# A change to a kernel

A Trainium2 kernel in raw Bass for eight cores. Each change is traced through the code before it is run; then its result is given, and at the end why.

## The inputs

From the reference program:

~~~python
D_MODEL = 1024
BATCH = 2
SEQ = 8192
DEPTH = 1
GRID_W = 64
CTX_LEN = 256
HEAD_DIM = 64
N_Q_HEADS = 8
N_KV_HEADS = 2
GQA_GROUP = N_Q_HEADS // N_KV_HEADS
WINDOW = 128
BLOCK = 128
ROPE_BASE = 10000.0
ROPE_PAIRS = HEAD_DIM // 4
N_GMLP_GROUPS = 8
GMLP_GROUP_DIM = 64
GMLP_WIDTH = N_GMLP_GROUPS * GMLP_GROUP_DIM
CHUNK = 128
FFN_HIDDEN = ((8 * D_MODEL // 3 + 255) // 256) * 256
Q_W = N_Q_HEADS * HEAD_DIM
KV_W = N_KV_HEADS * HEAD_DIM
IN_SPLITS = (Q_W, Q_W + KV_W, Q_W + 2 * KV_W, Q_W + 2 * KV_W + GMLP_WIDTH,
             Q_W + 2 * KV_W + 2 * GMLP_WIDTH, Q_W + 2 * KV_W + 2 * GMLP_WIDTH + D_MODEL)
IN_W = Q_W + 2 * KV_W + 2 * GMLP_WIDTH + 2 * D_MODEL
LN_EPS = 1e-5
NEG_INF = -1e30
DEEPNORM_ALPHA = (2 * DEPTH) ** 0.25
DEEPNORM_BETA = (8 * DEPTH) ** -0.25
kernel_name = 'hybrid_window_gqa_gmlp_dit_block'
def setup_inputs(seed: int = 0) -> dict:
    key = jax.random.key(seed)
    ks = jax.random.split(key, 21)
    f32 = jnp.float32
    def nrm(k, shape, s):
        return jax.random.normal(k, shape, f32) * s
    return {
        'x': nrm(ks[0], (BATCH, SEQ, D_MODEL), 1.0),
        'c': nrm(ks[1], (BATCH, D_MODEL), 1.0),
        'ctx': nrm(ks[2], (BATCH, CTX_LEN, D_MODEL), 1.0),
        'c_ctx': nrm(ks[3], (D_MODEL,), 1.0),
        'w_ada': nrm(ks[4], (DEPTH, D_MODEL, 6 * D_MODEL), 0.5 * D_MODEL ** -0.5),
        'b_ada': nrm(ks[5], (DEPTH, 6 * D_MODEL), 0.02),
        'w_in': nrm(ks[6], (DEPTH, D_MODEL, IN_W), D_MODEL ** -0.5),
        'attn_sink': nrm(ks[7], (DEPTH, N_Q_HEADS), 0.5),
        'gmlp_ln_g': 1.0 + nrm(ks[8], (DEPTH, GMLP_WIDTH), 0.02),
        'gmlp_ln_b': nrm(ks[9], (DEPTH, GMLP_WIDTH), 0.02),
        'w_spatial': nrm(ks[10], (DEPTH, N_GMLP_GROUPS, CHUNK, CHUNK), CHUNK ** -0.5),
        'b_spatial': 1.0 + nrm(ks[11], (DEPTH, N_GMLP_GROUPS, CHUNK), 0.02),
        'w_branch_a': nrm(ks[12], (DEPTH, Q_W, D_MODEL), Q_W ** -0.5),
        'w_branch_b': nrm(ks[13], (DEPTH, GMLP_WIDTH, D_MODEL), GMLP_WIDTH ** -0.5),
        'w_out': nrm(ks[14], (DEPTH, D_MODEL, D_MODEL), DEEPNORM_BETA * D_MODEL ** -0.5),
        'ln1_g': 1.0 + nrm(ks[15], (DEPTH, D_MODEL), 0.02),
        'ln1_b': nrm(ks[16], (DEPTH, D_MODEL), 0.02),
        'w_ffn_in': nrm(ks[17], (DEPTH, D_MODEL, 2 * FFN_HIDDEN), D_MODEL ** -0.5),
        'w_ffn_out': nrm(ks[18], (DEPTH, FFN_HIDDEN, D_MODEL), DEEPNORM_BETA * FFN_HIDDEN ** -0.5),
        'ln2_g': 1.0 + nrm(ks[19], (DEPTH, D_MODEL), 0.02),
        'ln2_b': nrm(ks[20], (DEPTH, D_MODEL), 0.02),
    }
~~~

## The kernel

This version passes the check below. Parts that the changes do not touch are left out, as marked.

~~~python
import numpy as np
from contextlib import ExitStack
import concourse.bass as bass
import concourse.mybir as mybir
from concourse.bass_utils import run_bass_kernel_spmd
F32 = mybir.dt.float32
BF16 = mybir.dt.bfloat16
AF = mybir.ActivationFunctionType
ALU = mybir.AluOpType
NCORES = 8
D = 1024
T = 2048
NT = 16
TH = 2304
NTH = 18
CTX = 256
FFH = 2816
NF = 22
FG = 2
NR = NF // FG
ALPHA = 2.0 ** 0.25
EPS = 1e-5
SEQ = 8192
IN_SPLITS = (512, 640, 768, 1280, 1792, 2816, 3840)
DEBUG_STOP = None
class Sched:
    ENG = ('pe', 'act', 'dve', 'pool', 'sp')
    def __init__(self):
        self.q = {e: [] for e in self.ENG}
        self.cnt = {e: 0 for e in self.ENG}
        self.waited = {e: {} for e in self.ENG}
        self.dmacnt = {}
    def _resolve(self, eng, deps):
        ws = []
        stack = [deps]
# ... lines 36 to 44 left out
        for (p, t) in flat:
            if self.waited[eng].get(p, 0) >= t:
                continue
            self.waited[eng][p] = t
            ws.append((p, t))
        return ws
    def op(self, eng, fn, deps=(), sig=True):
        ws = self._resolve(eng, deps)
        tick = None
        if sig:
            self.cnt[eng] += 1
            tick = (eng, self.cnt[eng])
        self.q[eng].append((ws, fn, eng if sig else None, 1))
        return tick
    def dma(self, eng, fn, key, deps=()):
        ws = self._resolve(eng, deps)
        self.dmacnt[key] = self.dmacnt.get(key, 0) + 16
        self.q[eng].append((ws, fn, 'dma:' + key, 16))
        return ('dma:' + key, self.dmacnt[key])
    def barrier(self):
        ticks = [(e, c) for e, c in self.cnt.items() if c > 0]
        ticks += [('dma:' + k, c) for k, c in self.dmacnt.items()]
        for e in self.ENG:
            ws = self._resolve(e, ticks)
            if ws:
                self.q[e].append((ws, None, None, 0))
    def emit(self, nc, es):
        sems = {}
        for e in self.ENG:
            sems[e] = es.enter_context(nc.semaphore("s_" + e))
        for k in self.dmacnt:
            sems['dma:' + k] = es.enter_context(nc.semaphore("d_" + k))
        block = es.enter_context(nc.Block())
        reg = {'pe': block.tensor, 'act': block.scalar, 'dve': block.vector,
               'pool': block.gpsimd, 'sp': block.sync}
        for e in self.ENG:
            items = self.q[e]
            def body(engine, items=items):
                for (ws, fn, sigkey, inc) in items:
                    for (p, t) in ws:
                        engine.wait_ge(sems[p], t)
                    if fn is None:
                        continue
                    ins = fn(engine)
                    if sigkey is not None:
                        ins.then_inc(sems[sigkey], inc)
            reg[e](body)
class Arena:
    def __init__(self, nc, es, nbytes):
        self.t = es.enter_context(nc.sbuf_tensor("arena", [128, nbytes // 2], BF16))
        self.nbytes = nbytes
        self.top = 0
        self.marks = {}
# ... lines 98 to 115 left out
def run_pipeline(stages, n_items, hook=None):
    K = len(stages)
    for it in range(n_items + K - 1):
        for k in reversed(range(K)):
            i = it - k
            if 0 <= i < n_items:
                stages[k](i)
        if hook is not None:
            hook(it)
def build_nc(debug_stop=None):
    nc = bass.Bass("TRN2", target_bir_lowering=False)
    es = ExitStack()
    S = Sched()
    def din(name, shape):
        return nc.dram_tensor(name, list(shape), F32, kind="ExternalInput").ap()
# ... lines 131 to 157 left out
    out_d = nc.dram_tensor("out", [T, D], F32, kind="ExternalOutput").ap()
    xmid_d = nc.dram_tensor("xmid_d", [T, D], F32).ap()
    dbg = {}
    ARENA_BYTES = 212736
    A = Arena(nc, es, ARENA_BYTES)
    bank = es.enter_context(nc.psum_tensor("bank", [128, 8 * 512], F32))
    def bk(i):
        return bank[:, i * 512:(i + 1) * 512]
    def bk2(i):
        return bank[:, i * 512:(i + 2) * 512]
    def bkb(i):
        return bk(i).bitcast(BF16)
# ... lines 170 to 185 left out
    CONST_END = A.top
    RA = A.top
    hT, _, nbA = A.alloc(BF16, [8, TH])
    RB = A.top
    RB_SIZE = 64 * 1024
    A.top = RB + RB_SIZE
    RC = A.top
    RC_SIZE = 36 * 1024
    A.top = RC + RC_SIZE
    RD = A.top
    RD_SIZE = 32 * 1024
    A.top = RD + RD_SIZE
    RE = A.top
    RE_SIZE = ARENA_BYTES - RE
    assert RE_SIZE >= 24 * 1024, RE_SIZE
    o = RB
    qT, _, nb = A.alloc(BF16, [4, T], at=o); o += nb
    guT, _, nb = A.alloc(BF16, [4, T], at=o); o += nb
    vn, _, nb = A.alloc(BF16, [NT, 512], at=o); o += nb
    RK = o
    kT, _, nb = A.alloc(BF16, [TH], at=o); o += nb
    kcT, _, nb = A.alloc(BF16, [CTX], at=o); o += nb
    vaug, _, nb = A.alloc(BF16, [NTH, 2, 66], at=o); o += nb
    vcaug, _, nb = A.alloc(BF16, [2, 2, 66], at=o); o += nb
    RB_END = o
    assert RK == RB + 48 * 1024 and o <= RB + RB_SIZE, (o - RB)
    yaT, ybT, h2T = qT, guT, hT
    def sp_load(dst, src, key='const', deps=()):
        return S.dma('sp', lambda e, dst=dst, src=src: e.dma_start(out=dst, in_=src), key, deps)
    def pool_cast_load(dst, src, key, deps=()):
        return S.dma('pool', lambda e, dst=dst, src=src: e.dma_start(out=dst, in_=src, max_dma_last_dim=4096), key, deps)
    def flat(ap):
        return ap.rearrange('p a b -> p (a b)')
    def colpos(ti):
        return {0: 2048, NT + 1: 2176}.get(ti, (ti - 1) * 128)
    o = RC
    wqk, _, nb = A.alloc(BF16, [5, 8, 128], at=o); o += nb
    wu, _, nb = A.alloc(BF16, [4, 8, 128], at=o); o += nb
    wvvb, _, nb = A.alloc(BF16, [8, 640], at=o); o += nb
    hcT, _, nb = A.alloc(BF16, [8, CTX], at=o); o += nb
    scb, _, nb = A.alloc(BF16, [8, 128], at=o); o += nb
    wst, _, nb = A.alloc(BF16, [8, 128], at=o); o += nb
    assert o <= RC + RC_SIZE, (o - RC)
    wring0 = [A.alloc(BF16, [8, 512], at=RB + i * 8192)[0] for i in range(4)]
    xin = [A.alloc(F32, [D], at=RD + i * 4096)[0] for i in range(4)]
    ropet = [A.alloc(F32, [2, 512], at=RD + 20 * 1024 + i * 4096)[0] for i in range(2)]
    rt1 = [A.alloc(F32, [512], at=RD + 28 * 1024 + i * 2048)[0] for i in range(2)]
    cvec_f, _, _ = A.alloc(F32, [16], at=RE)
    badac, _, _ = A.alloc(F32, [64], at=RE + 64)
    g1bc, _, nb = A.alloc(F32, [1024], at=RE + 384)
    RE_FREE = RE + 384 + nb
    wring1 = [A.alloc(BF16, [8, 512], at=RE_FREE + i * 8192)[0] for i in range(2)]
    gvb = [A.alloc(F32, [512], at=RE_FREE + 16 * 1024 + i * 2048)[0] for i in range(2)]
    xnh = [A.alloc(BF16, [D], at=at)[0] for at in (
        RD + 16 * 1024, RD + 18 * 1024, RE_FREE + 20 * 1024, RE_FREE + 22 * 1024)]
    rt2 = [A.alloc(F32, [512], at=RB_END + i * 2048)[0] for i in range(2)]
    qraw = [A.alloc(BF16, [512], at=RB_END + 4096)[0], qraw1]
    assert RB_END + 5120 <= RB + RB_SIZE and RE_FREE + 24 * 1024 <= ARENA_BYTES
    groups = [[('x', 1 + 4 * g + i) for i in range(4)] for g in range(4)]
    groups.append([('x', 0), ('x', NT + 1), ('c', 0), ('c', 1)])
    t_cvec = sp_load(cvec_f, cvec, 'cvec')
    t_badac = sp_load(badac, badac_d, 'badac')
    t_ident = pool_cast_load(ident, ident_d, 'ident')
    xin_free = [None] * 4
    t_x = {}
    def x_load(g, i, deps=()):
        kindt, ti = groups[g][i]
        src = xh if kindt == 'x' else ctxb
        t_x[(g, i)] = S.dma('sp', lambda e, i=i, src=src, ti=ti: e.dma_start(out=xin[i], in_=src[ti * 128:(ti + 1) * 128, :]),
                            'xin%d' % i, deps=[xin_free[i], deps])
    for i in range(4):
        x_load(0, i)
    t_wada0 = {}
    for blk in (0, 2, 1, 3):
        t_wada0[blk] = pool_cast_load(flat(wring0[blk]), wada[blk], 'wada_e%d' % blk)
    t_m2 = S.op('pool', lambda e: e.memset(neghalf, -0.5))
    t_m3 = S.op('pool', lambda e: e.memset(epst, EPS))
    t_vones = S.op('pool', lambda e: e.memset(vaug[:, :, :, 64:66], 1.0))
    t_vcones = S.op('pool', lambda e: e.memset(vcaug[:, :, :, 64:66], 1.0))
    rope_free = [None, None]
    t_rope = [None] * 5
    def rope_load(g, deps=()):
        n_ = 512 if g < 4 else 256
        sp_load(ropet[g % 2][:, 0, 0:n_], ropec_d[:, g * 512:g * 512 + n_], 'rope%d' % (g % 2), deps=[rope_free[g % 2], deps])
        t_rope[g] = sp_load(ropet[g % 2][:, 1, 0:n_], ropes_d[:, g * 512:g * 512 + n_], 'rope%d' % (g % 2))
    t_wqk, t_wu = [None] * 5, [None] * 4
    first = [('u', 0), ('u', 1), ('q', 0), ('u', 2), ('q', 1), ('u', 3), ('q', 2), ('q', 3), ('q', 4)]
    for kd, m in first:
        if kd == 'u':
            t_wu[m] = pool_cast_load(flat(wu[:, m]), wu_d[m], 'wu%d' % m)
        else:
            t_wqk[m] = pool_cast_load(flat(wqk[:, m]), wqk_d[m], 'wqk%d' % m)
        if (kd, m) == ('q', 0):
            t_perm = pool_cast_load(perm, perm_d, 'perm')
    t_wvvb = pool_cast_load(flat(wvvb), wvvb_d, 'wvvb')
    T_CONST, t_gb = [t_m2], []
    def cb_load():
        for dst, src in ((flat(wst), wst_d), (glbb, glb_d), (flat(masks), masks_d)):
            T_CONST.append(pool_cast_load(dst, src, 'cb'))
    def sp_consts():
        t_gb.append(sp_load(g1bc, badabc_d[:, 0:1024], 'g1b'))
        t_gb.append(sp_load(g2bc, badabc_d[:, 1024:2048], 'g2b'))
        for dst, src in ((bsbc, bsbc_d), (esink, esink_d), (glgc, glgc_d)):
            T_CONST.append(sp_load(dst, src))
    rope_load(0, t_wada0[3])
    t_sc = S.op('act', lambda e: e.activation(out=sc, in_=cvec_f, func=AF.Silu), deps=[t_cvec])
    t_scb = S.op('pool', lambda e: e.tensor_copy(out=scb, in_=sc[:, 0:8].unsqueeze(2).to_broadcast([128, 8, 128])),
                 deps=[t_sc])
    colkind = {0: 0, 1: 0, 2: 1, 3: 1, 6: 2, 7: 2, 8: 3, 9: 3}
    bcform = {4: (0, 0), 5: (0, 1), 10: (1, 0), 11: (1, 1)}
    t_g = {}
    modc4 = modc.rearrange('p (a b c) -> p a b c', a=4, b=8)
    fb_free = [None] * 8
    def mod_mm(blk, wb_, t_w, pm, t_bank):
        kind = colkind[blk]
        t_l = None
        for s in range(4):
            col = (kind * 8 + (blk % 2) * 4 + s) * 2
            for k in range(8):
                t_l = S.op('pe', lambda e, k=k, s=s, col=col, wb_=wb_, pm=pm: e.matmul(
                    pm[:, col:col + 2], lhsT=wb_[:, k, s * 128:(s + 1) * 128], rhs=sc[:, k:16:8],
                    start=(k == 0), stop=(k == 7)), deps=[t_w, t_sc, t_bank] if k == 0 else (),
                    sig=(k == 7 and s == 3))
        return t_l
    def mod_out(blk, pm, t_mm):
        kind = colkind[blk]
        lo = (kind * 8 + (blk % 2) * 4) * 2
        hi = lo + 8
        t0_ = S.op('dve', lambda e: e.tensor_tensor(out=modc[:, lo:hi], in0=pm[:, lo:hi], in1=badac[:, lo:hi], op=ALU.add),
                   deps=[t_mm, t_badac])
        if kind in (1, 3):
            t0_ = S.op('dve', lambda e: e.tensor_scalar(out=modc[:, lo:hi], in0=modc[:, lo:hi], scalar1=1.0,
                                                        scalar2=None, op0=ALU.add), deps=[t0_])
        return t0_
    def mcol(kind, chunk, which):
        return modc4[:, kind, chunk, which:which + 1]
    dq = {'blocks': [4, 5, 6, 7, 8, 9], 'issued': [], 'n_issued': 0, 'n_done': 0}
    ring1_free = [None, None]
    t_modc23 = []
    def p0_issue():
        if dq['n_issued'] >= len(dq['blocks']):
            return
        blk = dq['blocks'][dq['n_issued']]
        slot = dq['n_issued'] % 2
        dq['n_issued'] += 1
        t_w = pool_cast_load(flat(wring1[slot]), wada[blk], 'wada_d%d' % slot, deps=[ring1_free[slot]])
        dq['issued'].append((blk, slot, t_w))
    def p0_compute(bank):
        blk, slot, t_w = dq['issued'][dq['n_done']]
        dq['n_done'] += 1
        wb_ = wring1[slot]
        pb = bk(bank)
        if blk in colkind:
            ring1_free[slot] = t_mm = mod_mm(blk, wb_, t_w, pb, fb_free[bank])
            t_e = mod_out(blk, pb, t_mm)
            t_modc23.append(t_e)
        else:
            which, half = bcform[blk]
            for k in range(8):
                t_mm = S.op('pe', lambda e, k=k, pb=pb, wb_=wb_: e.matmul(
                    pb, lhsT=scb[:, k, :], rhs=wb_[:, k, :], start=(k == 0), stop=(k == 7)),
                    deps=[t_w, t_scb, fb_free[bank]] if k == 0 else (), sig=(k == 7))
            ring1_free[slot] = t_mm
            dst = (g1bc if which == 0 else g2bc)[:, half * 512:(half + 1) * 512]
            t_e = S.op('dve', lambda e, dst=dst, pb=pb: e.tensor_tensor(out=dst, in0=pb, in1=dst, op=ALU.add),
                       deps=[t_mm, t_gb[which]])
            t_g[(which, half)] = t_e
        fb_free[bank] = t_e
    ln = [dict(ag=[None] * 4, xn=[None] * 4) for _ in groups]
    xnh_free = [None] * 4
    mv_free = [None] * 4
    t_hT = [[None] * 8 for _ in groups]
    def ln_stats(g, i):
        st = stt[:, i]
        mv = mvr[:, i]
        S.op('dve', lambda e: e.bn_stats(out=st[:, 0:6], in_=xin[i][:, 0:512]), deps=[t_x[(g, i)], mv_free[i]], sig=False)
        t1 = S.op('dve', lambda e: e.bn_stats(out=st[:, 6:12], in_=xin[i][:, 512:1024]))
        ln[g]['ag'][i] = S.op('dve', lambda e: e.bn_aggr(out=mv[:, 0:2], in_=st[:, 0:12]), deps=[t1])
    def ln_rstd(g):
        t1 = S.op('pool', lambda e: e.tensor_scalar(out=mvr[:, 0:4, 4:5], in0=mvr[:, 0:4, 1:2], scalar1=EPS, scalar2=None,
                                                    op0=ALU.add), deps=ln[g]['ag'])
        t2 = S.op('pool', lambda e: e.tensor_tensor(out=mvr[:, 0:4, 2:3], in0=mvr[:, 0:4, 4:5],
                                                    in1=neghalf[:, 0:4].unsqueeze(2), op=ALU.pow), deps=[t1, t_m2])
        ln[g]['rs'] = S.op('dve', lambda e: e.scalar_tensor_tensor(
            out=mvr[:, 0:4, 3:4], in0=mvr[:, 0:4, 0:1], scalar=-1.0, in1=mvr[:, 0:4, 2:3], op0=ALU.mult, op1=ALU.mult),
            deps=[t2])
    def ln_norm(g, i):
        mv = mvr[:, i]
        t_n = S.op('act', lambda e, mv=mv: e.activation(out=xnh[i], in_=xin[i], func=AF.Identity, scale=mv[:, 2:3], bias=mv[:, 3:4]),
                   deps=[ln[g]['rs'], xnh_free[i]])
        ln[g]['xn'][i] = t_n
        xin_free[i] = t_n
        mv_free[i] = t_n
        if g + 1 < len(groups):
            x_load(g + 1, i, t_wada0[3])
    def tp_view(bank, half):
        return bkb(bank)[:, half * 512:(half + 1) * 512]
    def ln_turn(g, chunks, banks):
        for i in range(4):
            for n, c in enumerate(chunks):
                t_tr = S.op('pe', lambda e, c=c, i=i, dst=tp_view(banks[n // 2], n % 2)[:, i * 128:(i + 1) * 128]: e.transpose(
                    dst, xnh[i][:, c * 128:(c + 1) * 128], ident),
                    deps=([fb_free[b_] for b_ in banks] + [t_ident] if i == 0 else []) + [ln[g]['xn'][i]] if n == 0 else (),
                    sig=(n == len(chunks) - 1))
            if chunks[-1] == 7:
                xnh_free[i] = t_tr
        ln[g][('tr', chunks[0])] = t_tr
    def ln_out(g, chunks, banks, t_mod):
        t_tr = ln[g][('tr', chunks[0])]
        for n, c in enumerate(chunks):
            src = tp_view(banks[n // 2], n % 2)
            eng = 'dve' if (c // 2) % 2 == 0 else 'act'
            parts = [(hT[:, c, g * 512:(g + 1) * 512], src, 0)] if g < 4 else [
                (hT[:, c, 2048:2304], src[:, 0:256], 0), (hcT[:, c, :], src[:, 256:512], 1)]
            for dst, sr, which in parts:
                if eng == 'act':
                    t_e = S.op('act', lambda e, dst=dst, sr=sr, c=c, which=which: e.activation(
                        out=dst, in_=sr, func=AF.Identity, scale=mcol(1, c, which), bias=mcol(0, c, which)),
                        deps=[t_tr, t_mod[c // 4]])
                else:
                    t_e = S.op('dve', lambda e, dst=dst, sr=sr, c=c, which=which: e.tensor_scalar(
                        out=dst, in0=sr, scalar1=mcol(1, c, which), scalar2=mcol(0, c, which), op0=ALU.mult, op1=ALU.add),
                        deps=[t_tr, t_mod[c // 4]])
            fb_free[banks[n // 2]] = t_hT[g][c] = t_e
    qraw_free = [None, None]
    rt_free = [None, None]
    t_qg = [[] for _ in range(4)]
    t_kg = [None] * 5
    t_gu = [[] for _ in range(4)]
    gvb_free = [None, None]
    t_v = [None] * NTH
    t_vc = [None] * 2
    t_vn = [None] * NT
    cnt = {'qk': 0, 'u': 0}
    qk_open = []
    v_open = []
    def qk_mm(m, g, pairs=((0, 1), (2, 1))):
        i = cnt['qk']; cnt['qk'] += 1
        b0, b1 = pairs[i % 2]
        n_ = 512 if g < 4 else 256
        pq = bk(b0)[:, 0:n_]
        for k in range(8):
            t_mm = S.op('pe', lambda e, k=k, pq=pq, m=m, rhs=hT[:, k, g * 512:g * 512 + n_]: e.matmul(
                pq, lhsT=wqk[:, m, k, :], rhs=rhs, start=(k == 0), stop=(k == 7)),
                deps=[t_wqk[m], fb_free[b0], t_hT[g][k]] if k == 0 else [t_hT[g][k]], sig=(k == 7))
        r = i % 2
        t_raw = S.op('act', lambda e, dst=qraw[r][:, 0:n_], pq=pq: e.activation(out=dst, in_=pq, func=AF.Copy),
                     deps=[t_mm, qraw_free[r]])
        qk_open.append((m, g, n_, b0, b1, r, t_mm, t_raw))
    def qk_rope():
        m, g, n_, b0, b1, r, t_mm, t_raw = qk_open.pop(0)
        pq, ps_ = bk(b0)[:, 0:n_], bk(b1)[:, 0:n_]
        t_pm = S.op('pe', lambda e, ps_=ps_, src=qraw[r][:, 0:n_]: e.matmul(ps_, lhsT=perm, rhs=src, start=True, stop=True),
                    deps=[t_raw, t_perm, fb_free[b1]])
        qraw_free[r] = t_pm
        rp = ropet[g % 2]
        t_1 = S.op('dve', lambda e, dst=rt1[r][:, 0:n_], pq=pq, rp=rp, n_=n_: e.tensor_tensor(
            out=dst, in0=pq, in1=rp[:, 0, 0:n_], op=ALU.mult), deps=[t_mm, t_raw, t_rope[g], rt_free[r]])
        t_2 = S.op('dve', lambda e, dst=rt2[r][:, 0:n_], ps_=ps_, rp=rp, n_=n_: e.tensor_tensor(
            out=dst, in0=ps_, in1=rp[:, 1, 0:n_], op=ALU.mult), deps=[t_pm])
        fb_free[b0] = t_2
        fb_free[b1] = t_2
        rope_free[g % 2] = t_2
        dst = qT[:, m, g * 512:g * 512 + n_] if m < 4 else kT[:, g * 512:g * 512 + n_]
        t_3 = S.op('pool', lambda e, dst=dst, a=rt1[r][:, 0:n_], b=rt2[r][:, 0:n_]: e.tensor_tensor(
            out=dst, in0=a, in1=b, op=ALU.add), deps=[t_1, t_2])
        rt_free[r] = t_3
        if m < 4:
            t_qg[g].append(t_3)
        else:
            t_kg[g] = t_3
        return t_pm
    def u_bank(banks):
        b_ = banks[cnt['u'] % len(banks)]
        cnt['u'] += 1
        return b_
    def u_unit(m, g, banks=(4, 5)):
        b_ = u_bank(banks)
        for k in range(8):
            t_mm = S.op('pe', lambda e, k=k, pq=bk(b_), m=m, g=g: e.matmul(
                pq, lhsT=wu[:, m, k, :], rhs=hT[:, k, g * 512:(g + 1) * 512],
                start=(k == 0), stop=(k == 7)), deps=[t_wu[m], fb_free[b_], t_hT[g][k]] if k == 0 else [t_hT[g][k]], sig=(k == 7))
        fb_free[b_] = t_e = S.op('act', lambda e, pq=bk(b_), m=m, g=g: e.activation(
            out=guT[:, m, g * 512:(g + 1) * 512], in_=pq, func=AF.Gelu_apprx_tanh), deps=[t_mm])
        t_gu[g].append(t_e)
    def v_unit(g, b_, tiles=(0, 1, 2, 3)):
        for i in tiles:
            kindt, ti = groups[g][i]
            lh = hT[:, :, colpos(ti):colpos(ti) + 128] if kindt == 'x' else hcT[:, :, ti * 128:(ti + 1) * 128]
            for k in range(8):
                t_mm = S.op('pe', lambda e, k=k, pv=bk(b_)[:, i * 128:(i + 1) * 128], lh=lh: e.matmul(
                    pv, lhsT=lh[:, k, :], rhs=wvvb[:, k, 0:128], start=(k == 0), stop=(k == 7)),
                    deps=[t_wvvb, fb_free[b_], t_hT[g]] if i == k == 0 else (), sig=(k == 7))
        if tiles[-1] < 3:
            return
        pv = bk(b_).rearrange('p (t a b) -> p t a b', t=4, a=2)
        outs = [(vaug[:, 1 + 4 * g:5 + 4 * g], pv)] if g < 4 else [(vaug[:, 0:NT + 2:NT + 1], pv[:, 0:2]), (vcaug, pv[:, 2:4])]
        for dst, src in outs:
            fb_free[b_] = t_e = S.op('act', lambda e, dst=dst[:, :, :, 0:64], src=src: e.activation(out=dst, in_=src, func=AF.Copy),
                                     deps=[t_mm, t_vones, t_vcones])
        for kindt, ti in groups[g]:
            (t_v if kindt == 'x' else t_vc)[ti] = t_e
        return t_mm
    def vb_unit(g, i, banks=(4, 5)):
        mt = 4 * g + i
        b_ = u_bank(banks)
        for k in range(8):
            t_mm = S.op('pe', lambda e, k=k, pvb=bk(b_), lh=hT[:, k, mt * 128:(mt + 1) * 128]: e.matmul(
                pvb, lhsT=lh, rhs=wvvb[:, k, 128:640], start=(k == 0), stop=(k == 7)),
                deps=[t_wvvb, fb_free[b_], t_hT[g]] if k == 0 else (), sig=(k == 7))
        r = mt % 2
        fb_free[b_] = t_ge = S.op('act', lambda e, g_=gvb[r], pvb=bk(b_): e.activation(out=g_, in_=pvb, func=AF.Gelu_apprx_tanh),
                                  deps=[t_mm, gvb_free[r]])
        v_open.append((mt, t_ge))
    def vn_stats():
        mt, t_ge = v_open[0]
        r = mt % 2
        st = stt[:, 4 + r]; mv = mvr[:, 4 + r]
        t1 = S.op('dve', lambda e: e.bn_stats(out=st[:, 0:6], in_=gvb[r]), deps=[t_ge, st_free[4 + r]])
        t2 = S.op('dve', lambda e: e.bn_aggr(out=mv[:, 0:2], in_=st[:, 0:6]), deps=[t1])
        t3 = S.op('pool', lambda e: e.tensor_scalar(out=mv[:, 4:5], in0=mv[:, 1:2], scalar1=EPS, scalar2=None,
                                                    op0=ALU.add), deps=[t2])
        v_open[0] = (mt, S.op('pool', lambda e: e.tensor_tensor(out=mv[:, 2:3], in0=mv[:, 4:5], in1=neghalf[:, 0:1],
                                                                op=ALU.pow), deps=[t3, t_m2]))
    def vn_norm():
        mt, t_rs = v_open.pop(0)
        r = mt % 2
        mv = mvr[:, 4 + r]
        t_n = S.op('dve', lambda e: e.tensor_scalar(out=vn[:, mt, :], in0=gvb[r], scalar1=mv[:, 0:1], scalar2=mv[:, 2:3],
                                                    op0=ALU.subtract, op1=ALU.mult), deps=[t_rs])
        gvb_free[r] = t_n
        st_free[4 + r] = t_n
        t_vn[mt] = t_n
    for i in range(4):
        ln_stats(0, i)
    ln_rstd(0)
    for i in range(4):
        ln_norm(0, i)
    rope_load(1, t_wvvb)
    ln_turn(0, list(range(8)), [4, 5, 6, 7])
    t_mod = [[], []]
    for blk in (0, 2, 1, 3):
        pm_ = bk(blk)
        t_l = mod_mm(blk, wring0[blk], t_wada0[blk], pm_, None)
        t_e = mod_out(blk, pm_, t_l)
        fb_free[blk] = t_e
        t_mod[blk % 2].append(t_e)
    ln_out(0, list(range(8)), [4, 5, 6, 7], t_mod)
    PAIRS = [((0, 1), (3,)), ((2, 3), (6,)), ((4, 5), (7,)), ((6, 7), (3,))]
    def group_seq(g):
        s = []
        if g == 0:
            for n, (kd, m) in enumerate(first):
                s += [(u_unit, m, g)] if kd == 'u' else [(qk_mm, m, g)]
                if n and first[n - 1][0] == 'q':
                    s += [(qk_rope,)]
            s += [(vb_unit, g, 0), (qk_rope,), (vb_unit, g, 1), (vb_unit, g, 2), (vb_unit, g, 3)]
        else:
            for m in range(4):
                s += [(qk_mm, m, g), (u_unit, m, g), (qk_rope,), (vb_unit, g, m)]
            s += [(qk_mm, 4, g)]
        return s
    def do(seq, side):
        n = 0
        for fn, *args in seq:
            fn(*args)
            if fn is qk_rope:
                continue
            if fn is vb_unit:
                if len(v_open) > 1:
                    vn_norm()
                vn_stats()
            elif v_open:
                vn_norm()
            for sfn, *sargs in side.get(n, []):
                sfn(*sargs)
            n += 1
    s0 = {5: [(ln_stats, 1, 0)], 6: [(ln_stats, 1, 1)], 7: [(ln_stats, 1, 2)], 8: [(ln_stats, 1, 3), (ln_rstd, 1)],
          9: [(ln_norm, 1, 0), (ln_norm, 1, 1)], 10: [(ln_norm, 1, 2), (ln_norm, 1, 3)],
          11: [(ln_turn, 1, (0, 1, 2, 3), (6, 7)), (ln_turn, 1, (4, 5, 6, 7), (2, 3))],
          12: [(ln_out, 1, (0, 1, 2, 3), (6, 7), t_mod), (ln_out, 1, (4, 5, 6, 7), (2, 3), t_mod), (p0_issue,)]}
    def side_of(g, at, last):
        side = {}
        def put(n, *work):
            side.setdefault(min(n, last), []).extend(work)
        for i in range(4):
            if g < 4:
                put(at + i, (ln_stats, g, i))
                put(at + 4 + i, (ln_norm, g, i))
            else:
                put(at + i, (ln_norm, g, i))
            n = at + (8 if g < 4 else 4) + i
            if i:
                put(n, (ln_out, g) + PAIRS[i - 1] + (t_mod,))
            put(n, (ln_turn, g) + PAIRS[i])
        if g < 4:
            side[at + 3].append((ln_rstd, g))
        put(n + 1, (ln_out, g) + PAIRS[3] + (t_mod,))
        return side
    def bs_sum():
        for g in range(8):
            t_b2 = S.op('pe', lambda e, g=g: e.matmul(
                bk(7)[(g % 2) * 64:(g % 2 + 1) * 64, (g // 2) * 128:(g // 2 + 1) * 128],
                lhsT=glbb[:, g * 64:(g + 1) * 64], rhs=wst[:, g, :], start=True, stop=True),
                deps=[T_CONST, fb_free[7]] if g == 0 else (), sig=(g == 7))
        fb_free[7] = S.op('dve', lambda e: e.tensor_tensor(out=bsbc, in0=bk(7), in1=bsbc, op=ALU.add), deps=[t_b2, T_CONST])
        T_CONST.append(fb_free[7])
    def add(side, n, *work):
        side.setdefault(n, []).extend(work)
    s1 = side_of(2, 1, 12)
    add(s1, 1, (sp_consts,))
    add(s1, 2, (p0_issue,))
    add(s1, 3, (cb_load,))
    add(s1, 8, (p0_compute, 6))
    add(s1, 12, (p0_issue,))
    s2 = side_of(3, 0, 12)
    add(s2, 1, (p0_compute, 7), (p0_issue,))
    add(s2, 3, (bs_sum,))
    add(s2, 6, (p0_compute, 6))
    for i in range(4):
        add(s2, min(10 + i, 12), (ln_stats, 4, i))
    add(s2, 12, (ln_rstd, 4), (p0_issue,))
    do(group_seq(0), s0)
    v_unit(0, u_bank((4, 5)))
# ... lines 610 to 621 left out
    for k in range(8):
        t_mm = S.op('pe', lambda e, k=k, pq=bk(b_)[:, 0:CTX]: e.matmul(pq, lhsT=wqk[:, 4, k, :], rhs=hcT[:, k, :],
                                                                     start=(k == 0), stop=(k == 7)),
                    deps=[fb_free[b_], t_hT[4]] if k == 0 else (), sig=(k == 7))
    fb_free[b_] = t_kc = S.op('act', lambda e, pq=bk(b_)[:, 0:CTX]: e.activation(out=kcT, in_=pq, func=AF.Copy), deps=[t_mm])
    vn_norm()
    v_unit(4, u_bank((4, 5)))
# ... lines 629 to 633 left out
    def rstd_part(slot, deps):
        mv = mvr[:, slot]
        t4 = S.op('dve', lambda e: e.reciprocal(out=mv[:, 2:3], in_=mv[:, 4:5]), deps=[deps])
        t5 = S.op('dve', lambda e: e.scalar_tensor_tensor(out=mv[:, 3:4], in0=mv[:, 0:1], scalar=-1.0, in1=mv[:, 2:3],
                                                          op0=ALU.mult, op1=ALU.mult), deps=[t4])
        return mv[:, 0:1], mv[:, 2:3], mv[:, 3:4], t5
    NPT = 10
    PT = [A.alloc(BF16, [8, 128], at=RD + i * 2048)[0] for i in range(NPT)]
# ... lines 642 to 649 left out
    dens, _, _ = A.alloc(F32, [2, 16], at=RB_END + 4096)
    t_esk = S.op('act', lambda e: e.activation(out=esink, in_=esink, func=AF.Exp), deps=[T_CONST])
    esk = esink
    ws_free = [None, None]
    wo = {'t': None}
    def wout_step(n):
        r, k, hs = n % 2, n // 2, slice((n % 2) * 512, (n % 2 + 1) * 512)
        if n < 2:
            ws_free[r] = t_pend
        t_l = S.dma('sp', lambda e, dst=wstage[r], n=n: e.dma_start(out=dst, in_=wout_d[:, n * 512:(n + 1) * 512]),
                    'wos%d' % r, deps=[ws_free[r]])
        wo['t'] = S.op('pool', lambda e, k=k, hs=hs, src=wstage[r]: e.tensor_tensor(
            out=woutb[:, k, hs], in0=src, in1=g1bc[:, hs], op=ALU.mult), deps=[t_l, t_g1, ring1_free])
        ws_free[r] = wo['t']
# ... lines 664 to 666 left out
    def gmlp_tile(t):
        b0 = 6 + t % 2
        pf = bk(b0)
        for c in range(4):
            for gi in range(2):
                g = 2 * c + gi
                outp = pf[gi * 64:(gi + 1) * 64, c * 128:(c + 1) * 128]
                t_mm = S.op('pe', lambda e, outp=outp, g=g, t=t: e.matmul(
                    outp, lhsT=vn[:, t, g * 64:(g + 1) * 64], rhs=wst[:, g, :], start=True, stop=True),
                    deps=[fb_free[b0], t_vn[t]] if (c == 0 and gi == 0) else (), sig=(c == 3 and gi == 1))
        gm[t] = t_mm
# ... lines 678 to 685 left out
        fb_free[b0] = t_sb
# ... lines 687 to 696 left out
    def att_srcs(j):
        srcs = []
        for s in range(3):
            kt = j + s
            kg = 4 if kt in (0, NT + 1) else (kt - 1) // 4
            srcs.append((kT[:, colpos(kt):colpos(kt) + 128], vaug[:, kt], t_v[kt], t_kg[kg]))
        for s in range(2):
            srcs.append((kcT[:, s * 128:(s + 1) * 128], vcaug[:, s], t_vc[s], t_kc))
        return srcs
    def att_scores(j, s):
# ... lines 707 to 716 left out
        for kv in range(2):
            t_mm = S.op('pe', lambda e, psb=bk(2 * i2 + kv), ksrc=ksrc, kv=kv, j=j, first=not masked: e.matmul(
                psb, lhsT=ksrc[kv * 64:(kv + 1) * 64, :], rhs=qT[kv * 64:(kv + 1) * 64, :, j * 128:(j + 1) * 128],
                start=first, stop=True), deps=[s_free[i2], t_k, t_qg[j // 4]] if kv == 0 else (), sig=(kv == 1))
        t_e = S.op('act', lambda e, pt=PT[slot], psb=bk2(2 * i2): e.activation(
            out=pt.rearrange('p a b -> p (a b)'), in_=psb, func=AF.Exp, scale=0.125),
            deps=[t_mm, pt_free[slot]])
        s_free[i2] = t_e
        if s == 0:
            t_e = S.op('dve', lambda e, pt=PT[slot], mi=int(j > 0): e.tensor_tensor(
                out=pt, in0=pt, in1=masks[:, mi:mi + 1, :].to_broadcast([128, 8, 128]), op=ALU.mult), deps=[t_e, T_CONST])
        att[j]['p'][s] = t_e
    def att_pv(j, kv, gs):
        base = (j % 2) * 5
# ... lines 731 to 770 left out
        fb_free[b0] = t_ya[j]
# ... lines 772 to 780 left out
    def wc1_load(n):
        m, h = n // 2, n % 2
        dst, src = ((flat(wab[m]), wc1_d[m][:, 0:1024]), (flat(wg[m]), wc1_d[m][:, 1024:3072]))[h]
        t_wc1[m][h] = pool_cast_load(dst, src, 'wc1_%d' % m, [t_pend])
# ... lines 785 to 821 left out
    NWK = 5
# ... lines 823 to 825 left out
    NWR = 3
    w1 = [A.alloc(BF16, [8, 512], at=RC + i * 8192)[0] for i in range(NWR)]
    sgb = [A.alloc(F32, [512], at=RC + 24 * 1024 + i * 2048)[0] for i in range(2)]
    act_at = [RB + f * 4096 for f in range(16)] + [RD + f * 4096 for f in range(6)]
    act = [A.alloc(BF16, [T], at=at)[0] for at in act_at]
    w2_at = [RC + 28 * 1024, RC + 32 * 1024, RD + 24 * 1024, RD + 28 * 1024] + [RE + 384 + i * 4096 for i in (1, 2, 3, 4, 5, 6, 0)]
    w2 = [A.alloc(BF16, [FG, 1024], at=at)[0] for at in w2_at]
    t_ln1 = [sp_load(ln1b, ln1b_d.rearrange('p (a b) -> p a b', a=2), 'ln1', [t_att, t_wout]), sp_load(ln1g, ln1g_d, 'ln1', [t_wout])][-1]
    fb_free = [s_free[0], s_free[0], s_free[1], s_free[1], o_free[0], o_free[1], fb_free[6], fb_free[7]]
# ... lines 835 to 843 left out
    def c1_pe(tg, m):
        tok = slice(tg * 512, (tg + 1) * 512)
        d = c1[(tg, m)] = {}
        for name, bank, w, lo, n, src, dep in (
                ('ga', 0, wg[m], 0, 8, hT, [t_wc1[m]]), ('gb', 1, wg[m], 8, 8, hT, []),
                ('a', 2, wab[m], 0, 4, yaT, t_ya[4 * tg:4 * tg + 4]), ('b', 3, wab[m], 4, 4, ybT, t_yb[4 * tg:4 * tg + 4])):
            for k in range(n):
                t_mm = S.op('pe', lambda e, k=k, n=n, p=bk(bank), lhs=w[:, lo + k, :], rhs=src[:, k, tok]: e.matmul(
                    p, lhsT=lhs, rhs=rhs, start=(k == 0), stop=(k == n - 1)),
                    deps=[dep, fb_free[bank]] if k == 0 else (), sig=(k == n - 1))
            d[name] = t_mm
    def c1_act(tg, m):
        d = c1[(tg, m)]
        r = 2 * (m % 2)
        for i, name in enumerate(('ga', 'gb')):
            fb_free[i] = d['s' + name] = S.op('act', lambda e, dst=sga[r + i], p=bk(i): e.activation(
                out=dst, in_=p, func=AF.Sigmoid), deps=[d[name], sga_free[r + i]])
    def c1_out(tg, m):
        d = c1[(tg, m)]
        r = 2 * (m % 2)
        for i, (name, sig) in enumerate((('a', 'sga'), ('b', 'sgb'))):
            fb_free[2 + i] = t_p = S.op('dve', lambda e, dst=sga[r + i], p=bk(2 + i): e.tensor_tensor(
                out=dst, in0=p, in1=dst, op=ALU.mult), deps=[d[name], d[sig]])
        t_merged[(m, tg)] = S.op('pool', lambda e, dst=merged[tg % 2][:, m, :], a=sga[r], b=sga[r + 1]: e.tensor_tensor(
            out=dst, in0=a, in1=b, op=ALU.add), deps=[t_p, merged_free[tg % 2]])
        sga_free[r] = sga_free[r + 1] = t_merged[(m, tg)]
    def c2_x(t):
        c2[t]['x'] = S.dma('sp', lambda e, dst=wk[t % NWK], t=t: e.dma_start(out=dst, in_=xh[(t + 1) * 128:(t + 2) * 128, :]),
                           'wk%d' % (t % NWK), deps=[wk_free[t % NWK]])
    def c2_mm(t):
        tg = t // 4
        for half in range(2):
            for k in range(8):
                t_mm = S.op('pe', lambda e, k=k, p=bk(4 + half), lhs=merged[tg % 2][:, k, (t % 4) * 128:(t % 4 + 1) * 128],
                            rhs=woutb[:, k, half * 512:(half + 1) * 512]: e.matmul(
                    p, lhsT=lhs, rhs=rhs, start=(k == 0), stop=(k == 7)),
                    deps=[t_wout, fb_free[4 + half], [t_merged[(kk, tg)] for kk in range(8)]] if k == 0 else (), sig=(k == 7))
            c2[t][('mm', half)] = t_mm
        if t % 4 == 3:
            merged_free[tg % 2] = t_mm
    def c2_stats(t, slot, deps):
        w = wk[t % NWK]
        st = stt[:, slot]
        mv = mvr[:, slot]
        S.op('dve', lambda e: e.bn_stats(out=st[:, 0:6], in_=w[:, 0:512]), deps=[deps, st_free[slot]], sig=False)
        t1 = S.op('dve', lambda e: e.bn_stats(out=st[:, 6:12], in_=w[:, 512:1024]))
        t2 = S.op('dve', lambda e: e.bn_aggr(out=mv[:, 0:2], in_=st[:, 0:12]), deps=[t1])
        t3 = S.op('pool', lambda e: e.tensor_scalar(out=mv[:, 4:5], in0=mv[:, 1:2], scalar1=EPS, scalar2=None, op0=ALU.add),
                  deps=[t2])
        return S.op('pool', lambda e: e.tensor_tensor(out=mv[:, 2:3], in0=mv[:, 4:5], in1=neghalf[:, 0:1], op=ALU.pow),
                    deps=[t3, t_m2])
    def c2_evac(t):
        w = wk[t % NWK]
        for half in range(2):
            hs = slice(half * 512, (half + 1) * 512)
            fb_free[4 + half] = t_e = S.op('dve', lambda e, p=bk(4 + half), w=w[:, hs]: e.scalar_tensor_tensor(
                out=w, in0=w, scalar=ALPHA, in1=p, op0=ALU.mult, op1=ALU.add),
                deps=[c2[t][('mm', half)], c2[t]['x']])
        c2[t]['rs1'] = c2_stats(t, t % 4, [t_e])
    def c2_norm(t, slot, key, dst, deps):
        w = wk[t % NWK]
        mv = mvr[:, slot]
        t1 = S.op('dve', lambda e: e.scalar_tensor_tensor(
            out=mv[:, 3:4], in0=mv[:, 0:1], scalar=-1.0, in1=mv[:, 2:3], op0=ALU.mult, op1=ALU.mult), deps=[c2[t][key]])
        st_free[slot] = t2 = S.op('act', lambda e, w=w, dst=dst: e.activation(
            out=dst, in_=w, func=AF.Identity, scale=mv[:, 2:3], bias=mv[:, 3:4]), deps=[t1, deps])
        return t2
    def c2_norm1(t):
        w = wk[t % NWK]
        t_n = c2_norm(t, t % 4, 'rs1', w, ())
        c2[t]['g'] = S.op('pool', lambda e: e.tensor_tensor(out=w, in0=w, in1=ln1g, op=ALU.mult), deps=[t_n, t_ln1])
    def c2_xmid(t):
        w = wk[t % NWK]
        t_b = S.op('dve', lambda e: e.tensor_tensor(
            out=w.rearrange('p (a b) -> p a b', a=2), in0=w.rearrange('p (a b) -> p a b', a=2), in1=ln1b, op=ALU.add), deps=[c2[t]['g'], t_ln1])
        t_spill[t] = S.dma('sp', lambda e, t=t: e.dma_start(out=xmid_d[t * 128:(t + 1) * 128, :], in_=w),
                           'spill%d' % (t % NWK), deps=[t_b])
        c2[t]['rs2'] = c2_stats(t, 4 + t % 4, [t_b])
    def c2_norm2(t):
        c2[t]['n2'] = c2_norm(t, 4 + t % 4, 'rs2', xnb[t % 4], xnb_free[t % 4])
        wk_free[t % NWK] = [c2[t]['n2'], t_spill[t]]
    def c2_turn(t):
        c2[t]['tr'] = xnb_free[t % 4] = S.dma('sp', lambda e, src=xnb[t % 4], t=t: e.dma_start_transpose(
            out=h2T[:, :, t * 128:(t + 1) * 128], in_=src), 'turn%d' % (t % 4), deps=[c2[t]['n2']])
    def c2_out(g):
        for c in range(8):
            h = h2T[:, c, g * 512:(g + 1) * 512]
            deps = [[c2[4 * g + i]['tr'] for i in range(4)], t_modc]
            if c % 2 == 0:
                t_h2[g].append(S.op('dve', lambda e, h=h, c=c: e.tensor_scalar(
                    out=h, in0=h, scalar1=mcol(3, c, 0), scalar2=mcol(2, c, 0), op0=ALU.mult, op1=ALU.add), deps=deps))
            else:
                t_h2[g].append(S.op('act', lambda e, h=h, c=c: e.activation(
                    out=h, in_=h, func=AF.Identity, scale=mcol(3, c, 0), bias=mcol(2, c, 0)), deps=deps))
    w_free = [None] * NWR
# ... lines 939 to 943 left out
    def load_w1(r):
        slot = r % NWR
        t_w1[r] = pool_cast_load(flat(w1[slot]), wff1_d[r], 'wf1_%d' % slot, deps=[w_free[slot]])
    def load_w2(r, deps=()):
        t_w2[r] = pool_cast_load(flat(w2[r]), wff2_d[r], 'wf2_%d' % r, deps)
# ... lines 949 to 963 left out
    def gu_out(u):
        f, tg, b0, s_, t_p = u
        tok = slice(tg * 512, (tg + 1) * 512)
        fb_free[b0] = t_s = S.op('act', lambda e, dst=sgb[s_], p=bk(b0): e.activation(out=dst, in_=p, func=AF.Silu),
                                 deps=[t_p[0], sg_free[s_]])
        fb_free[b0 + 1] = sg_free[s_] = t_act[(f, tg)] = S.op('dve', lambda e, f=f, p=bk(b0 + 1), sg=sgb[s_]: e.tensor_tensor(
            out=act[f][:, tok], in0=p, in1=sg, op=ALU.mult), deps=[t_p[1], t_s, t_spill[NT - NWK:] if f >= 16 else None])
    wg2 = [A.alloc(BF16, [8, 512], at=RD + i * 8192)[0] for i in range(2)]
    scb2, _, _ = A.alloc(BF16, [8, 128], at=RD + 16 * 1024)
    t_g2 = []
    def g2_unit():
        b0 = gu['pairs'][gu['i'] % len(gu['pairs'])]
        gu['i'] += 1
        for half in range(2):
            for k in range(8):
                t_mm = S.op('pe', lambda e, k=k, p=bk(b0 + half), half=half: e.matmul(
                    p, lhsT=scb2[:, k, :], rhs=wg2[half][:, k, :], start=(k == 0), stop=(k == 7)),
                    deps=[t_wg2, t_scb2, fb_free[b0 + half]] if k == 0 else (), sig=(k == 7))
            fb_free[b0 + half] = t_e = S.op('dve', lambda e, dst=g2bc[:, half * 512:(half + 1) * 512], p=bk(b0 + half): e.tensor_tensor(
                out=dst, in0=p, in1=dst, op=ALU.add), deps=[t_mm, t_gb[1]])
            t_g2.append(t_e)
    steps = {}
    def at(slot, fn, *args):
        steps.setdefault(slot, []).append((fn, args))
    def run(slot):
        for fn, args in steps.pop(slot, []):
            fn(*args)
# ... lines 991 to 1048 left out
    NXM, NY = 3, 3
# ... lines 1050 to 1066 left out
    def xm_load(t):
        r3 = t % NXM
        tl[t]['x'] = S.dma('sp', lambda e, t=t, r3=r3: e.dma_start(out=xm[r3], in_=xmid_d[t * 128:(t + 1) * 128, :]),
                           'xm%d' % r3, deps=[t_gu_end, t_spill[t], xm_free[r3]])
    def dn_pieces(t):
        n = 2 if t < NT - 1 else 4
        return [((t % 4 * 2 + i) % 8, slice(i * D // n, (i + 1) * D // n)) for i in range(n)]
    def dn_mm(t):
        tl[t]['mm'] = []
        for b_, cs in dn_pieces(t):
            for f in range(NF):
                t_mm = S.op('pe', lambda e, pd=bk(b_)[:, 0:cs.stop - cs.start], f=f, t=t, cs=cs: e.matmul(
                    pd, lhsT=act[f][:, t * 128:(t + 1) * 128], rhs=w2[f // FG][:, f % FG, cs],
                    start=(f == 0), stop=(f == NF - 1)),
                    deps=([fb_free[b_]] if f == 0 else []) + [t_w2[f // FG], t_act[(f, t // 4)]], sig=(f == NF - 1))
            tl[t]['mm'].append(t_mm)
    def dn_evac(t):
# ... lines 1084 to 1096 left out
        tl[t]['ag'] = S.op('dve', lambda e, mv=mv, st=st, n=len(pieces): e.bn_aggr(out=mv[:, 0:2], in_=st[:, 0:6 * n]), deps=[t_c])
        tl[t]['sq'] = S.op('act', lambda e, mv=mv: e.activation(out=mv[:, 4:5], in_=mv[:, 1:2], func=AF.Sqrt,
                                                                bias=epst[:, 0:1], scale=1.0), deps=[tl[t]['ag']])
    def dn_norm(t):
# ... lines 1101 to 1126 left out
def finish(nc, es, S, dbg, final_ticks):
    dbg_ticks = []
    for name, spec in dbg.items():
        ap, shape = spec[0], spec[1]
        dt_ = spec[2] if len(spec) > 2 else F32
        d = nc.dram_tensor("dbg_" + name, list(shape), dt_, kind="ExternalOutput").ap()
        dbg_ticks.append(S.dma('sp', lambda e, d=d, ap=ap: e.dma_start(out=d, in_=ap), 'dbg', deps=final_ticks))
    S.barrier()
    S.emit(nc, es)
    es.close()
    return nc
def _rope_tables(start):
# ... lines 1139 to 1142 left out
    C = np.zeros((64, TH), np.float64)
# ... lines 1144 to 1151 left out
    C = C.astype(np.float32)
    Sg = Sg.astype(np.float32)
    return np.concatenate([C, C], 0), np.concatenate([Sg, Sg], 0)
def _perm_matrix():
    P = np.zeros((128, 128), np.float32)
    for m in range(128):
        d = m % 64
        dd = d % 32
        partner = d + 16 if dd < 16 else d - 16
        P[(m // 64) * 64 + partner, m] = 1.0
    return P
# ... lines 1163 to 1172 left out
    def ktile(w):
        n = w.shape[1]
        return np.ascontiguousarray(w.reshape(8, 128, n).transpose(1, 0, 2)).reshape(128, 8 * n)
# ... lines 1176 to 1180 left out
    def mtile(w):
        m = w.shape[1] // 128
        return np.ascontiguousarray(w.reshape(8, 128, m, 128).transpose(2, 1, 0, 3)).reshape(m, 128, 1024)
# ... lines 1184 to 1235 left out
    for core in range(NCORES):
# ... lines 1237 to 1249 left out
        m.update(xh=xhalo, ctxb=np.ascontiguousarray(ctx[b]), cvec=cv, ropec=rc, ropes=rs, masks=np.ascontiguousarray(mk))
        in_maps.append(m)
    return in_maps
_NC_CACHE = {}
def kernel(**inputs):
    in_maps = prep_inputs(inputs)
    if 'nc' not in _NC_CACHE:
        _NC_CACHE['nc'] = build_nc(None)
    nc = _NC_CACHE['nc']
    res = run_bass_kernel_spmd(nc, in_maps, core_ids=list(range(NCORES)))
    out = np.zeros((2, SEQ, D), np.float32)
    for core in range(NCORES):
        b = core // 4
        seg = core % 4
        out[b, seg * T:(seg + 1) * T] = res.results[core]["out"]
    return out
~~~

## The check

Each version is built for the chip and then run in the instruction-level simulator with its race detector on. The run must end, and the outputs must be finite and agree with the reference within bounds. A version can fail by a data race, a semaphore race, a deadlock, NaN or inf, wrong values, a read of memory that it has not written, or a refusal by the build. The simulator fills memory that was never written with NaN and refuses most reads of bytes that still belong to an earlier tile. The race detector takes semaphore waits and drains, with what follows from them, as order. Queue order serves between TensorE's matmuls and transposes, except in the row-tile case below; on another engine it does not order a compute instruction's write after an earlier compute instruction's read, whatever the distance. It also counts as data races, when nothing orders them, two engines on one PSUM bank and 32-partition quadrant, reads included; two matmuls from different row tiles of one tiling mode into one bank and quadrant; and two Pool instructions in which different Q7 cores both read or both write the same 16 partitions, the cores being counted from each operand's start partition. A wait on an engine's compute instruction covers its earlier compute instructions. Most reads of SBUF or PSUM bytes last written under another tensor's name are refused, padding included.

## Change 1, to the kernel above

~~~diff
--- before.py
+++ after.py
@@ -394,7 +394,7 @@
         t_tr = ln[g][('tr', chunks[0])]
         for n, c in enumerate(chunks):
             src = tp_view(banks[n // 2], n % 2)
-            eng = 'dve' if (c // 2) % 2 == 0 else 'act'
+            eng = 'act' if (c // 2) % 2 == 0 else 'dve'
             parts = [(hT[:, c, g * 512:(g + 1) * 512], src, 0)] if g < 4 else [
                 (hT[:, c, 2048:2304], src[:, 0:256], 0), (hcT[:, c, :], src[:, 256:512], 1)]
             for dst, sr, which in parts:
~~~

### Trace

1. The single hunk is in `ln_out`. It swaps the engine chosen per chunk: pairs with `(c // 2) % 2 == 0` (chunks 0, 1, 4, 5) go from DVE to ACT, and chunks 2, 3, 6, 7 go from ACT to DVE. It touches PSUM reads of `tp_view(banks[n // 2], n % 2)`, bf16 writes of `hT` and `hcT`, the scalars `mcol(1, ..)` and `mcol(0, ..)`, the ticks `fb_free[bank]` and `t_hT[g][c]`, and the counts on `s_act` and `s_dve`.

2. Do the two branches compute the same value? ACT: `Identity, scale=mcol(1, c, which), bias=mcol(0, c, which)`, that is scale·x + bias. DVE: `scalar1=mcol(1,..), scalar2=mcol(0,..), op0=mult, op1=add`. Same formula, fp32 pointer scalars in SBUF, a bf16 PSUM source at byte offset 0 or 1024 of a bank, which both engines may read at element alignment. Only rounding can differ.

3. Can two engines meet on one bank? The Trainium skill, PSUM — Partial Sum Buffer, counts an ACT read against a DVE read of one bank and quadrant as a collision. Group 0: chunks 0..7, banks [4,5,6,7]: bank 4 (0,1) ACT, bank 5 (2,3) DVE, bank 6 (4,5) ACT, bank 7 (6,7) DVE. Group 1: (0,1,2,3) on (6,7): bank 6 ACT, bank 7 DVE; (4,5,6,7) on (2,3): bank 2 ACT, bank 3 DVE. `PAIRS`: (0,1) bank 3 ACT, (2,3) bank 6 DVE, (4,5) bank 7 ACT, (6,7) bank 3 DVE. Every chunk list starts at an even c, so `n // 2` and `c // 2` group alike: one engine per bank per call.

4. Is each bank released correctly? `fb_free[banks[n // 2]] = t_hT[g][c] = t_e` keeps the tick of the odd chunk, on the same engine as the even chunk, and a wait on it covers the earlier instruction. For g = 4 both parts of a chunk run on one engine and `t_e` is the second. Bank 3, used twice in `PAIRS`: `ln_turn` of PAIRS[3] waits on `fb_free[b_] for b_ in banks`, then the DVE read waits on `t_tr`. The ACT read of (0,1) is thus ordered before the DVE read of (6,7), through PE.

5. Are previous users of a bank ordered before the new reader? Each read depends on `t_tr`, the last transpose, whose first sibling waited on `fb_free` of every bank. That chain does not depend on the reading engine. Between turn and out, s0 slot 11 turns into 6,7,2,3 and slot 12 follows `vb_unit` on banks (4,5). These neighbours are PE writes to other banks.

6. Does the ACT read of `modc` rely on DVE queue order? `mod_out` writes on DVE. `t_mod[blk % 2]` collects blocks 0, 2 in `t_mod[0]` (kinds 0, 1, chunks 0-3) and 1, 3 in `t_mod[1]` (chunks 4-7), the tick for kind 1 being the `+1.0` op. Both branches wait on `t_mod[c // 4]`. Chunks 0, 1 on ACT wait on `t_mod[0]`, chunks 4, 5 on `t_mod[1]`; `_resolve` skips a wait only if that engine already waited that high. The flattening lines of `_resolve` are left out.

7. Do readers of `hT` get both engines' writes? `qk_mm` and `u_unit` wait on `t_hT[g][k]` for every k. `vb_unit` and the `kcT` matmul wait on the list `t_hT[g]` / `t_hT[4]`, which carries ticks of both engines. `v_unit` waits on `t_hT[g]` at `i == k == 0`; split calls would sit in lines left out, and PE keeps earlier waits. Each tick names its own engine, so the swap carries through.

8. Write-after-read on destinations? `hT` in RA and `hcT` in RC get their first write here; no printed line overlays them earlier. Later overwrites: `c2_turn` writes `h2T` after `n2`, which chains from PE matmuls that came after the `t_hT` waits. `modc` columns of kinds 2, 3 written later are other bytes than kinds 0, 1.

9. Did anything lean on a wait that `ln_out` made as a side effect? ACT used to observe `t_tr` and `t_mod`, and still does, through chunks 0, 1, 4, 5 (for `PAIRS`, turns 0 and 2). ACT's `ln_norm` write to `xnh[i]` has its own `xnh_free[i]`, set when `chunks[-1] == 7`. DVE neighbours `ln_stats` (`t_x`, `mv_free`), `qk_rope` (`t_mm, t_raw, t_rope, rt_free`, `t_pm`) and `vn_norm` (`t_rs`) carry explicit deps. `t_1` reads `pq` after `t_raw`, so that bank pair stays ordered.

10. Deadlock or semaphore trouble? Every dep is a tick made earlier in Python order and queues fill in that order, so no cycle forms. Each engine gets four chunks per group as before, so totals on `s_act` and `s_dve` are unchanged; ticks are recomputed. No space grows.

11. No fault was found. The riskiest new access is the ACT read of bank 3 or 4 for chunks 0, 1 together with `modc`, closed by `deps=[t_tr, t_mod[c // 4]]`, with reuse closed by `fb_free[banks[n // 2]] = t_hT[g][c] = t_e`. The residual risk is an implicit order in unprinted lines. The version is expected to pass.

Verdict before the run: it passes the check (chance of passing: 93 in 100).

### Result

The version passed the check. It also gave the right result on a Trainium2 chip.

## Why change 1 passed

A near version failed with a data race:

~~~text
PsumBankConflict: PSUM bank conflict (core 0): DVE READ(bank) and the earlier Activation READ(bank) both use PSUM bank 4, partitions 0-31, and nothing orders them: the earlier instruction is Activation instruction #6 and engine DVE is only synchronized with Activation instructions through #5.
Prior Instruction I-5983 : ACT Activation out=[dt.bfloat16@arena_set+5568:[[106368, 128], [1, 512]]] in=[dt.bfloat16@bank_set+4096:[[8192, 128], [1, 512]], dt.float32@arena_set+400:[[53184, 128], [1, 1]], dt.float32@arena_set+416:[[53184, 128], [1, 1]], 0] func=ActivationFunctionType.Identity  update:S[s_act]++1
[cut]
~~~

From that version to this one:

~~~diff
--- before.py
+++ after.py
@@ -395,5 +395,5 @@
         for n, c in enumerate(chunks):
             src = tp_view(banks[n // 2], n % 2)
-            eng = 'act' if c % 2 == 0 else 'dve'
+            eng = 'act' if (c // 2) % 2 == 0 else 'dve'
             parts = [(hT[:, c, g * 512:(g + 1) * 512], src, 0)] if g < 4 else [
                 (hT[:, c, 2048:2304], src[:, 0:256], 0), (hcT[:, c, :], src[:, 256:512], 1)]
@@ -407,6 +407,5 @@
                         out=dst, in0=sr, scalar1=mcol(1, c, which), scalar2=mcol(0, c, which), op0=ALU.mult, op1=ALU.add),
                         deps=[t_tr, t_mod[c // 4]])
-            t_hT[g][c] = t_e
-            fb_free[banks[n // 2]] = [t_hT[g][c - 1], t_e] if n % 2 else t_e
+            fb_free[banks[n // 2]] = t_hT[g][c] = t_e
     qraw_free = [None, None]
     rt_free = [None, None]
~~~

The weak place is the PSUM read in `ln_out`. `src = tp_view(banks[n // 2], n % 2)` puts two chunks in one bank, and both branches wait only on `deps=[t_tr, t_mod[c // 4]]`, so no ACT read and DVE read of one call are ordered. The deciding rule stands in the Trainium skill, PSUM — Partial Sum Buffer: two engines on one bank and quadrant collide, read against read included, even on disjoint columns. The message applies the same rule.

The swap holds because the engine is still chosen by `(c // 2) % 2`. Every printed chunk list starts at an even `c`, so both halves of a bank go to one engine: in group 0, banks 4 and 6 to ACT, banks 5 and 7 to DVE.

The near version chose by `c % 2`. I-5983 reads `bank_set+4096`, which at 1024 bf16 per bank is the first half of bank 4, chunk 0. It is ACT #6, after `t_sc` and four `ln_norm` calls. DVE knew ACT only through #5, the last `ln_norm`, by way of `t_tr`. The DVE instruction is cut from the message; it is likely chunk 1, the other half of bank 4. The passing kernel reads the same two halves of bank 4, but the `c // 2` pairing puts both reads on ACT. The near version on a chip: not run.

The trace in hindsight. Step 3 decided it: it listed the banks of every printed call, found one engine per bank, and named the read-against-read collision that the near version met. Step 11 ranked the ACT read of bank 3 or 4 together with `modc` as the main risk and named its waits as the cover, not that pairing.

Step 2 is false in "byte offset 0 or 1024 of a bank": for g = 4, `src[:, 256:512]` also starts at bytes 512 and 1536. These are still element-aligned, so the finding stands.

Step 6 rested on the left-out lines of `_resolve`, step 7 on the left-out `v_unit` calls. The pass settles, for the simulator's detector, the doubt about an implicit order in unprinted lines.

To carry over. When a change reassigns which engine evacuates PSUM slices, list bank and engine for every slice of every call, and check that slices sharing a bank and quadrant go to one engine or have a wait between them, reads included.
